# A change to a kernel

A Trainium2 kernel in Tile for eight cores. Each change is traced through the code before it is run; then its result is given, and at the end why.

## The inputs

From the reference program:

~~~python
D_MODEL = 1024
BATCH = 1
SEQ = 512
DEPTH = 2
N_MIXERS = 2
N_A_LAYERS = (DEPTH + 1) // 2
N_B_LAYERS = DEPTH // 2
SSM_GROUP = 16
SSM_GROUPS = D_MODEL // SSM_GROUP
SSM_STATE = 64
N_DIR = 2
DT_MIN = 1e-3
DT_MAX = 1e-1
CONV_WIDTH = 3
MEM_LEN = 256
XATTN_HEADS = 4
XATTN_HEAD_DIM = D_MODEL // XATTN_HEADS
D_FF = 4 * D_MODEL
EPS = 1e-6
kernel_name = "hybrid_s5_shortconv_encoder"
~~~

The reference program's inputs, by name, type and shape, before any split over the cores:

~~~text
x: bfloat16 [1, 512, 1024]
mem: bfloat16 [1, 256, 1024]
norm_mix: bfloat16 [2, 1024]
norm_xattn: bfloat16 [2, 1024]
norm_mem: bfloat16 [2, 1024]
norm_ffn: bfloat16 [2, 1024]
norm_final: bfloat16 [1024]
a_w_in: bfloat16 [1, 1024, 1024]
a_lambda_re: bfloat16 [1, 2, 64, 64]
a_lambda_im: bfloat16 [1, 2, 64, 64]
a_log_dt: bfloat16 [1, 2, 64]
a_b_re: bfloat16 [1, 2, 64, 64, 16]
a_b_im: bfloat16 [1, 2, 64, 64, 16]
a_c_re: bfloat16 [1, 2, 64, 16, 64]
a_c_im: bfloat16 [1, 2, 64, 16, 64]
a_d: bfloat16 [1, 64, 16]
a_w_glu: bfloat16 [1, 1024, 1024]
a_w_out: bfloat16 [1, 1024, 1024]
b_w_in: bfloat16 [1, 1024, 3072]
b_conv_w: bfloat16 [1, 3, 1024]
b_w_out: bfloat16 [1, 1024, 1024]
x_w_q: bfloat16 [2, 1024, 1024]
x_w_kv: bfloat16 [2, 1024, 2048]
x_w_o: bfloat16 [2, 1024, 1024]
f_w1: bfloat16 [2, 1024, 4096]
f_w2: bfloat16 [2, 4096, 1024]
~~~

## The kernel

This version passes the check below. Parts that the changes do not touch are left out, as marked.

~~~python
import math
from concourse import mybir
from concourse import masks
F32, BF16, F16 = mybir.dt.float32, mybir.dt.bfloat16, mybir.dt.float16
AF = mybir.ActivationFunctionType
OP = mybir.AluOpType
AX = mybir.AxisListType
ALL = ("core_a", "core_b", "hbm")
GROUPS = [list(range(8))]
EPS = 1e-6
MAGIC = 12582912.0
TWO_PI = 6.283185
HALF = 256
# ... lines 14 to 27 left out
def kernel(tc, ins, outs):
# ... lines 29 to 34 left out
    with ExitStack() as st:
        cst = st.enter_context(tc.sbuf_pool(name="cst", bufs=1))
        wp = st.enter_context(tc.sbuf_pool(name="wp", bufs=1))
        wk = st.enter_context(tc.sbuf_pool(name="wk", bufs=2))
        ex = st.enter_context(tc.sbuf_pool(name="ex", bufs=2))
        pp = st.enter_context(tc.psum_pool(name="pp", bufs=4))
        s5_scope = tc.sbuf_pool(name="s5", bufs=1)
        s5 = s5_scope.__enter__()
        def mm(shape=None, dt=F32):
            return pp.tile(shape or [128, 512], dt, name="mm", tag="mm", bufs=4)
        def mk(shape=None, dt=F32):
            return pp.tile(shape or [128, 512], dt, name="mk", tag="mk", bufs=1)
        def tr(shape, dt):
            return pp.tile(shape, dt, name="tr", tag="tr", bufs=2)
        def sm(shape, dt=F32):
            return pp.tile(shape, dt, name="sm", tag="sm", bufs=1)
        dma = nc.sync.dma_start
        V, S, G, T = nc.vector, nc.scalar, nc.gpsimd, nc.tensor
        gate = []
        def later(inst):
            for g in gate:
                tc.add_manual_dep(inst.ins, g.ins.name, mybir.DependencyInfo(
# ... lines 57 to 64 left out
        PRE = S.preload_act_table_set
        PRE("natural_log_exp_and_others")
        xs = s5.tile([128, 4, 128], BF16, name="xs")
        gt = cst.tile([128, 128], BF16, name="gt")
        gt2 = cst.tile([128, 128], BF16, name="gt2")
        ldt = cst.tile([128, 2], BF16, name="ldt")
# ... lines 71 to 79 left out
        br = s5.tile([128, 8, 16], BF16, name="br")
        bi = s5.tile([128, 8, 16], BF16, name="bi")
        cr0 = s5.tile([128, 2, 64], BF16, name="cr0")
        ci0 = s5.tile([128, 2, 64], BF16, name="ci0")
# ... lines 84 to 95 left out
        mem = cst.tile([128, 2, 1024], BF16, name="mem")
        w_k, w_v, w_q, w_o, w_1, w_2 = [], [], [], [], [], []
# ... lines 98 to 100 left out
        def load_layer(i):
            w_q.append(wload(f"w_q{i}", ins["x_w_q"][i], 256))
            w_o.append(wload(f"w_o{i}", ins["x_w_o"][i], 128))
            w_1.append(wload(f"w_1{i}", ins["f_w1"][i], 512, 2))
            w_2.append(wload(f"w_2{i}", ins["f_w2"][i], 1024, 2))
        idf = cst.tile([128, 128], F32, name="idf")
        masks.make_identity(nc, idf[:])
        idb = cst.tile([128, 128], BF16, name="idb")
        V.tensor_copy(idb[:], idf[:])
        idh = cst.tile([128, 128], F16, name="idh")
        V.tensor_copy(idh[:], idf[:])
        oneb = cst.tile([128, 1], BF16, name="oneb")
        V.memset(oneb[:], 1.0)
        epst = cst.tile([128, 1], F32, name="epst")
        V.memset(epst[:], EPS)
        halfpi = cst.tile([128, 1], F32, name="halfpi")
        V.memset(halfpi[:], math.pi / 2)
        E = s5.tile([128, 18], F32, name="E")
        io = dict(channel_multiplier=0, allow_small_or_imprecise_dtypes=True)
        G.iota(E[0:64, 0:8], [[-1, 8]], base=7, **io)
        G.iota(E[64:128, 0:8], [[1, 8]], base=0, **io)
        G.iota(E[0:64, 8:16], [[1, 8]], base=1, **io)
        G.iota(E[64:128, 8:16], [[-1, 8]], base=8, **io)
        G.iota(E[:, 16:18], [[7, 2]], base=1, **io)
        K64 = s5.tile([128, 64], F32, name="K64")
        G.iota(K64[:], [[1, 64]], base=0, **io)
        Z = s5.tile([128, 8, 240], F16, name="Z")
        V.memset(Z[:], 0.0)
        V.tensor_copy(Z[:, :, 112:128], idh[:].rearrange("p (g h) -> p g h", g=8))
        sent = []
        def allgather(stream, src, dst, pattern):
            with tc.collective(replica_groups=GROUPS, shared_outs=[dst], sems=1, stream=stream) as cc:
                (recv,) = cc.sems
                inc = cc.remote_dma_broadcast_einops(dst, src, remote_sem=recv, repeat=pattern)
                sent.append(cc.last_trigger)
                cc.wait_inc(recv, inc, acquire=[dst])
        def alltoall(stream, src, dst, pattern):
            with tc.collective(replica_groups=GROUPS, shared_outs=[dst], sems=1, stream=stream) as cc:
                (recv,) = cc.sems
                inc = cc.remote_dma_broadcast_einops(dst, src, remote_sem=recv, rearrange=pattern)
                sent.append(cc.last_trigger)
                cc.wait_inc(recv, inc, acquire=[dst])
        def partial_ss(h, nb):
            sq = wk.tile([128, nb * 128], BF16, name="sq", tag="sq")
            S.activation(sq[:], h, AF.Square)
            ps = sm([128, nb])
            for b in range(nb):
                T.matmul(ps[:, b:b + 1], sq[:, b * 128:(b + 1) * 128], oneb[:], start=True, stop=True)
            return ps
        def send_norm(half, h, g):
            pay = ex.tile([128, HALF // 2 + 2], F32, name=f"pay{half}", tag=f"pay{half}")
            S.activation(pay[:, 0:HALF // 2].bitcast(F16), h, AF.Copy, scale=g)
            ps = partial_ss(h, 2)
            V.tensor_copy(pay[:, HALF // 2:], ps[:])
            ev = ex.tile([128, 8, HALF // 2 + 2], F32, name=f"ev{half}", tag=f"ev{half}", bufs=1)
            allgather(f"s{half}", pay[:], ev[:], "R p f -> S p R f")
            return ev
        def stats(ssv, nb, power):
            t = wk.tile([128, nb], F32, name="sst", tag="sst", bufs=4)
            V.tensor_reduce(t[:], ssv.rearrange("p r b -> p b r"), axis=AX.X, op=OP.add)
            r = wk.tile([128, nb], F32, name="rst", tag="rst", bufs=4)
            S.activation(r[:], t[:], AF.Ln, scale=1.0 / 1024, bias=epst[:])
            S.activation(r[:], r[:], AF.Exp, scale=power)
            return r
        def rows(r, nb, name, ps=None):
            ps = tr([128, nb, 128], F32) if ps is None else ps
            for b in range(nb):
                T.transpose(ps[:, b, :], r[:, b:b + 1].to_broadcast([128, 128]), idf[:])
            t = wk.tile([128, nb * 128], F32, name=name, tag=name)
            S.activation(t[:], ps[:].rearrange("p b t -> p (b t)"), AF.Copy)
            return t
# ... lines 172 to 190 stand in the diff
        xsq = wk.tile([128, 128], BF16, name="xsq", tag="xsq")
        for c in range(2):
            pay = ex.tile([128, HALF // 2 + 2], F32, name=f"pay{c}", tag=f"pay{c}")
            for b in range(2):
                S.activation(xsq[:], xs[:, 2 * c + b, :], AF.Square, accum_out=pay[:, HALF // 2 + b:HALF // 2 + b + 1])
            evx.append(pay)
        for c in range(2):
            pay = evx[c]
            S.activation(pay[:, 0:HALF // 2].bitcast(F16), xps[:, 2 * c:2 * c + 2, :].rearrange("p b t -> p (b t)"), AF.Copy, scale=g_mix[0])
# ... lines 200 to 207 stand in the diff
        w_glu = wload("w_glu", ins["a_w_glu"][0], 128)
        w_out = wload("w_out", ins["a_w_out"][0], 128)
        load_layer(0)
        b_in = wp.tile([128, 3, 8, 128], BF16, name="b_in")
        for s_ in range(3):
            later(dma(out=b_in[:, s_], in_=ins["b_w_in"][0][:, bass.ds(pid * 128 + s_ * 1024, 128)].rearrange("(k p) n -> p k n", p=128)))
        b_out = wload("b_out", ins["b_w_out"][0], 128)
# ... lines 215 to 346 stand in the diff
            ps = mm([128, 8, 128], F16)
            for g in range(8):
# ... lines 349 to 354 stand in the diff
            for g in range(8):
# ... lines 356 to 372 stand in the diff
                g = g2 * 2 + gg
                for r, o, js in ((0, 128, slice(0, 7)), (1, 0, slice(1, 8))):
                    for n, ct in enumerate((Cr, nCi)):
                        T.matmul(ps[:, gg, o:o + 112], BZ[:, r, n, g, :], ct[:, g, js, :].rearrange("p j h -> p (j h)"),
                                 start=(n == 0), stop=(n == 1))
# ... lines 378 to 416 stand in the diff
            for gg in range(4):
                g = g4 * 4 + gg
                T.matmul(ps[:, gg, :], U[:, g, :], M[:, g, :], start=True, stop=False)
                for s_, c_ in ((sr, Cr), (si, nCi)):
                    T.matmul(ps[:, gg, :], s_[:, g, :], c_[:, g].rearrange("p j h -> p (j h)"), start=False, stop=(s_ is si))
            S.activation(zT[:, :, g4 * 4:(g4 + 1) * 4, :].rearrange("k j g h -> k g j h"), ps[:].rearrange("k g (j h) -> k g j h", j=8), AF.Gelu_apprx_tanh)
# ... lines 423 to 429 stand in the diff
            V.tensor_copy(t[:].rearrange("p (k j) -> p j k", j=8), zps[:, :, c * 32:(c + 1) * 32])
            z.append(t)
# ... lines 432 to 483 stand in the diff
            ps = partial_ss(h[c][:], 2)
            V.tensor_copy(pay[:, :, 64:65], ps[:].unsqueeze(2))
            rep = e2.tile([128, 4, 2, 65], F32, name=f"qr{c}", tag=f"qr{c}", bufs=1)
            V.tensor_copy(rep[:].rearrange("p a e t -> p a (e t)"), pay[:].rearrange("p e t -> p (e t)").unsqueeze(1).to_broadcast([128, 4, 130]))
# ... lines 488 to 496 stand in the diff
                    for k in range(8):
                        T.matmul(ps[:, d, :], w_q[i][:, k, d * 128:(d + 1) * 128], qe[c][:, k, 0:64].bitcast(F16), start=(k == 0), stop=(k == 7))
                qh = wk.tile([128, 2, 128], F16, name="qh", tag="qh")
# ... lines 500 to 511 stand in the diff
                    for d in range(2):
                        T.matmul(ps[:, 0:256], a_[:, d, :], b_[:, d, :], start=(n == 0), stop=(n == 5))
                        n += 1
# ... lines 515 to 538 stand in the diff
                allgather(f"s{c}", o[:].rearrange("p d t -> p (d t)"), e[:].rearrange("p r d t -> p r (d t)"), "R p f -> S p R f")
                out_.append(e)
            return out_
        def xattn_out(i, c, e):
            ps = mm([128, 2, 128])
# ... lines 544 to 558 stand in the diff
                for f in range(2):
                    ft = f2_ * 2 + f
                    for m in range(4):
                        T.matmul(ps[:, f, :], w_2[i][:, m, ft * 128:(ft + 1) * 128], a[:, m, :], start=(m == 0), stop=(m == 3))
                if f2_ % 2:
                    V.tensor_copy(part[:, 2 * f2_:2 * f2_ + 2, :], ps[:])
                else:
# ... lines 566 to 614 stand in the diff
            gcc = wk.tile([128, HALF], F32, name="gcc", tag="gcc")
            V.tensor_tensor(gcc[:], pss[2][:, 0:HALF], rw[1][:], op=OP.mult)
            gcs.append(gcc)
        ecv = []
        for c in range(2):
            o = c * HALF
            ps = mm()
            for t_ in range(3):
                T.matmul(ps[:, 0:HALF], dgw[:, t_, :], zc[:, o + t_:o + t_ + HALF], start=(t_ == 0), stop=(t_ == 2))
            zp = ex.tile([128, HALF], F16, name=f"zp{c}", tag=f"pl{c}")
            V.tensor_tensor(zp[:], ps[:, 0:HALF], gcs[c][:], op=OP.mult)
# ... lines 626 to 640 stand in the diff
            pt = tr([128, 2, 128], F16)
            for b in range(2):
                T.transpose(pt[:, b, :], hg[:, b * 128:(b + 1) * 128], idh[:])
            pay = ex.tile([128, HALF // 2 + 2], F32, name=f"pay{c}", tag=f"pay{c}")
            V.tensor_copy(pay[:, 0:HALF // 2].bitcast(F16), pt[:].rearrange("p b f -> p (b f)"))
            V.tensor_copy(pay[:, HALF // 2:], ps[:])
            ev = ex.tile([128, 8, HALF // 2 + 2], F32, name=f"ev{c}", tag=f"ev{c}", bufs=1)
            allgather(f"s{c}", pay[:], ev[:], "R p f -> S p R f")
            r = stats(ev[:, :, HALF // 2:], 2, -0.5)
            ott = e2.tile([128, 2, 8, 128], BF16, name=f"pt{c}", tag=f"pt{c}", bufs=1)
            for b in range(2):
                ot = ott[:, b]
# ... lines 653 to 655 stand in the diff
~~~

## The check

Each version is built for the chip and then run in the instruction-level simulator with its race detector on. The run must end, and the outputs must be finite and agree with the reference within bounds. A version can fail by a data race, a semaphore race, a deadlock, NaN or inf, wrong values, a read of memory that it has not written, or a refusal by the build. The simulator fills memory that was never written with NaN and refuses most reads of bytes that still belong to an earlier tile. Tile gives a tile its slot at its first write; tiles of one tag take their slots in the order in which the code first writes them, while other ready work may be reordered; a deadlock over slots is found when the kernel is built.

## Change 1, to the kernel above

~~~diff
--- before.py
+++ after.py
@@ -172,19 +172,20 @@
         def gathered(ps, w, rhs, n=8, col=slice(0, 128)):
             for k in range(n):
                 T.matmul(ps, w[:, k, col], rhs(k), start=(k == 0), stop=(k == n - 1))
+        ET = mybir.EngineType
+        order = tc.manual_schedule(engines={ET.PE, ET.Activation, ET.DVE})
+        order.__enter__()
         def gains(src, name, alloc=None):
             gps = (alloc or tr)([128, 128], BF16)
             T.transpose(gps[:], src[:], idb[:])
             t = cst.tile([128, 128], F32, name=name)
             V.tensor_copy(t[:], gps[:])
             return t
-        act_order = tc.manual_schedule(engines={mybir.EngineType.Activation})
-        act_order.__enter__()
-        V.tensor_copy(gt[64:72, :].rearrange("g (r p) -> g r p", r=2), ldt[64:72, :].unsqueeze(2).to_broadcast([8, 2, 64]))
-        gc0 = gains(gt, "gc0")
         xps = tr([128, 4, 128], BF16)
         for b in range(4):
             T.transpose(xps[:, b, :], xs[:, b, :], idb[:])
+        V.tensor_copy(gt[64:72, :].rearrange("g (r p) -> g r p", r=2), ldt[64:72, :].unsqueeze(2).to_broadcast([8, 2, 64]))
+        gc0 = gains(gt, "gc0")
         h = [cst.tile([128, HALF], F32, name=f"h{c}") for c in range(2)]
         g_mix = [gc0[:, 32:33], gc0[:, 33:34]]
         evx = []
@@ -200,8 +201,6 @@
             ev = ex.tile([128, 8, HALF // 2 + 2], F32, name=f"ev{c}", tag=f"ev{c}", bufs=1)
             allgather(f"s{c}", pay[:], ev[:], "R p f -> S p R f")
             evx[c] = ev
-        for c in range(2):
-            V.tensor_copy(h[c][:], xps[:, 2 * c:2 * c + 2, :].rearrange("p b t -> p (b t)"))
         gate[:] = sent[-2:]
         later(dma(out=mem[:], in_=ins["mem"][0].rearrange("(b p) f -> p b f", p=128)))
         load_kv(0)
@@ -215,132 +214,133 @@
         load_kv(1)
         lre, lim = gc0[:, 0:8], gc0[:, 8:16]
         sc = lambda n, w: s5.tile([128, 8, w], F32, name=n)
+        s8 = lambda n: s5.tile([128, 8], F32, name=n)
         dt = s5.tile([128, 8], F32, name="dt")
         S.activation(dt[:], gc0[:, 64:72], AF.Exp)
+        for c in range(2):
+            S.activation(h[c][:], xps[:, 2 * c:2 * c + 2, :].rearrange("p b t -> p (b t)"), AF.Copy)
+        den, tmp8, qre, qim, am1 = s8("den"), s8("tmp8"), s8("qre"), s8("qim"), s8("am1")
+        V.tensor_tensor(den[:], lre, lre, op=OP.mult)
+        V.tensor_tensor(tmp8[:], lim, lim, op=OP.mult)
+        V.tensor_tensor(den[:], den[:], tmp8[:], op=OP.add)
+        V.reciprocal(den[:], den[:])
         alp = s5.tile([128, 8], F32, name="alp")
-        V.tensor_tensor(alp[:], lre, dt[:], op=OP.mult)
         tau = s5.tile([128, 8], F32, name="tau")
         V.scalar_tensor_tensor(tau[:], lim, 1.0 / (2 * math.pi), dt[:], op0=OP.mult, op1=OP.mult)
+        V.tensor_tensor(alp[:], lre, dt[:], op=OP.mult)
         Eb = E[:].unsqueeze(1).to_broadcast([128, 8, 18])
         mag = sc("mag", 18)
-        V.tensor_tensor(mag[:], Eb, alp[:].unsqueeze(2).to_broadcast([128, 8, 18]), op=OP.mult)
-        S.activation(mag[:], mag[:], AF.Exp)
         ang = s5.tile([128, 8, 18], F32, name="ang")
         rnd = s5.tile([128, 8, 18], F32, name="rnd")
         V.tensor_tensor(ang[:], Eb, tau[:].unsqueeze(2).to_broadcast([128, 8, 18]), op=OP.mult)
+        V.tensor_tensor(mag[:], Eb, alp[:].unsqueeze(2).to_broadcast([128, 8, 18]), op=OP.mult)
         V.tensor_scalar(rnd[:], ang[:], MAGIC, MAGIC, op0=OP.add, op1=OP.subtract)
         V.tensor_tensor(ang[:], ang[:], rnd[:], op=OP.subtract)
+        S.activation(mag[:], mag[:], AF.Exp)
+        cps = tr([128, 2, 128], BF16)
+        T.transpose(cps[:, 0, :], cr0[:].rearrange("q r p -> q (r p)"), idb[:])
+        T.transpose(cps[:, 1, :], ci0[:].rearrange("q r p -> q (r p)"), idb[:])
+        Cre = s5.tile([128, 8, 16], F16, name="Cre")
+        nCim = s5.tile([128, 8, 16], F16, name="nCim")
+        PRE("trig_and_small")
+        sinp, cosp = sc("sinp", 18), sc("cosp", 18)
+        S.activation(sinp[:], ang[:], AF.Sin, scale=TWO_PI)
+        aang = s5.tile([128, 8, 18], F32, name="aang")
+        S.activation(aang[:], ang[:], AF.Abs)
+        S.activation(cosp[:], aang[:], AF.Sin, scale=-TWO_PI, bias=halfpi[:])
         rot = s5.tile([128, 8, 64], F32, name="rot")
         rrd = s5.tile([128, 8, 64], F32, name="rrd")
         V.tensor_tensor(rot[:], K64[:].unsqueeze(1).to_broadcast([128, 8, 64]), ang[:, :, 17:18].to_broadcast([128, 8, 64]), op=OP.mult)
         V.tensor_scalar(rrd[:], rot[:], MAGIC, MAGIC, op0=OP.add, op1=OP.subtract)
         V.tensor_tensor(rot[:], rot[:], rrd[:], op=OP.subtract)
-        cps = tr([128, 2, 128], BF16)
-        T.transpose(cps[:, 0, :], cr0[:].rearrange("q r p -> q (r p)"), idb[:])
-        T.transpose(cps[:, 1, :], ci0[:].rearrange("q r p -> q (r p)"), idb[:])
-        Cre = s5.tile([128, 8, 16], F16, name="Cre")
-        nCim = s5.tile([128, 8, 16], F16, name="nCim")
-        S.activation(Cre[:], cps[:, 0, :].rearrange("q (g h) -> q g h", g=8), AF.Copy)
-        S.activation(nCim[:], cps[:, 1, :].rearrange("q (g h) -> q g h", g=8), AF.Copy, scale=-1.0)
-        sinp, cosp = sc("sinp", 18), sc("cosp", 18)
-        PRE("trig_and_small")
-        S.activation(sinp[:], ang[:], AF.Sin, scale=TWO_PI)
-        aang = s5.tile([128, 8, 18], F32, name="aang")
-        S.activation(aang[:], ang[:], AF.Abs)
-        S.activation(cosp[:], aang[:], AF.Sin, scale=-TWO_PI, bias=halfpi[:])
         sinr = s5.tile([128, 8, 64], F16, name="sinr")
         cosr = s5.tile([128, 8, 64], F16, name="cosr")
         S.activation(sinr[:], rot[:], AF.Sin, scale=TWO_PI)
-        S.activation(rot[:], rot[:], AF.Abs)
-        S.activation(cosr[:], rot[:], AF.Sin, scale=-TWO_PI, bias=halfpi[:])
+        arot = rrd
+        S.activation(arot[:], rot[:], AF.Abs)
+        S.activation(cosr[:], arot[:], AF.Sin, scale=-TWO_PI, bias=halfpi[:])
         PRE("natural_log_exp_and_others")
+        S.activation(Cre[:], cps[:, 0, :].rearrange("q (g h) -> q g h", g=8), AF.Copy)
+        S.activation(nCim[:], cps[:, 1, :].rearrange("q (g h) -> q g h", g=8), AF.Copy, scale=-1.0)
         are, aim = [s5.tile([128, 8, 16], F16, name=n) for n in ("are", "aim")]
         ar1, ai1 = s5.tile([128, 8], F32, name="ar1"), s5.tile([128, 8], F32, name="ai1")
+        V.tensor_tensor(ai1[:], mag[:, :, 16], sinp[:, :, 16], op=OP.mult)
+        V.tensor_tensor(aim[:], mag[:, :, 0:16], sinp[:, :, 0:16], op=OP.mult)
         V.tensor_tensor(ar1[:], mag[:, :, 16], cosp[:, :, 16], op=OP.mult)
-        V.tensor_tensor(ai1[:], mag[:, :, 16], sinp[:, :, 16], op=OP.mult)
         V.tensor_tensor(are[:], mag[:, :, 0:16], cosp[:, :, 0:16], op=OP.mult)
-        V.tensor_tensor(aim[:], mag[:, :, 0:16], sinp[:, :, 0:16], op=OP.mult)
+        a1i = ai1[:]
+        V.tensor_scalar(am1[:], ar1[:], -1.0, None, op0=OP.add)
+        t8 = s8("t8")
+        V.tensor_tensor(tmp8[:], a1i, lim, op=OP.mult)
+        V.tensor_tensor(qre[:], am1[:], lre, op=OP.mult)
+        V.tensor_tensor(qim[:], a1i, lre, op=OP.mult)
+        V.tensor_tensor(t8[:], am1[:], lim, op=OP.mult)
+        V.tensor_tensor(qre[:], qre[:], tmp8[:], op=OP.add)
+        V.tensor_tensor(qim[:], qim[:], t8[:], op=OP.subtract)
+        V.tensor_tensor(qre[:], qre[:], den[:], op=OP.mult)
+        V.tensor_tensor(qim[:], qim[:], den[:], op=OP.mult)
+        def cmul(eng, o_re, o_im, xr, xi, yr, yi, shape, tag, neg=False, mid=None):
+            t = []
+            for n in range(2):
+                big = s5.tile([128, 2, 5 if len(shape) == 4 else 8] + shape[2:], F16, name=f"{tag}{n}", tag=f"{tag}{n}", bufs=1)[:, :, 0:shape[1]]
+                t += [big[:, 0], big[:, 1]]
+            eng.tensor_tensor(t[0], xr, yr, op=OP.mult)
+            eng.tensor_tensor(t[1], xi, yi, op=OP.mult)
+            eng.tensor_tensor(o_re, t[0], t[1], op=OP.add if neg else OP.subtract)
+            if mid:
+                mid()
+            eng.tensor_tensor(t[2], xr, yi, op=OP.mult)
+            eng.tensor_tensor(t[3], xi, yr, op=OP.mult)
+            eng.tensor_tensor(o_im, t[2], t[3], op=OP.subtract if neg else OP.add)
+        Bre = s5.tile([128, 8, 16], F16, name="Bre")
+        Bim = s5.tile([128, 8, 16], F16, name="Bim")
+        q3 = lambda t: t[:].unsqueeze(2).to_broadcast([128, 8, 16])
+        cmul(V, Bre[:], Bim[:], q3(qre), q3(qim), br[:], bi[:], [128, 8, 16], "rq")
+        gc = gains(gt2, "gc", mk)
+        rs = [stats(evx[c][:, :, HALF // 2:], 2, -0.5) for c in range(2)]
         dec = s5.tile([128, 8, 64], F32, name="dec")
-        V.tensor_copy(dec[:], mag[:, :, 17:18].to_broadcast([128, 8, 64]))
-        V.memset(dec[:, :, 0:1], 0.0)
-        rx = []
-        for c in range(2):
-            r = stats(evx[c][:, :, HALF // 2:], 2, -0.5)
-            rx.append(rows(r, 2, "rb"))
-        usb = s5.tile([128, 8, 64], F16, name="usb")
+        G.tensor_copy(dec[:], mag[:, :, 17:18].to_broadcast([128, 8, 64]))
+        G.memset(dec[:, :, 0:1], 0.0)
+        psu = []
         for c in range(2):
             ps = mm()
             gathered(ps[:, 0:HALF], w_in, lambda k: evx[c][:, k, 0:HALF // 2].bitcast(F16))
-            V.tensor_tensor(usb[:, :, c * 32:(c + 1) * 32].rearrange("p j k -> p k j"),
-                            ps[:, 0:HALF].rearrange("p (k j) -> p k j", j=8),
-                            rx[c][:].rearrange("p (k j) -> p k j", j=8), op=OP.mult)
+            psu.append(ps)
+        rx = [rows(rs[c], 2, "rb") for c in range(2)]
+        usb = s5.tile([128, 8, 64], F16, name="usb")
+        def put_u():
+            for c in range(2):
+                V.tensor_tensor(usb[:, :, c * 32:(c + 1) * 32].rearrange("p j k -> p k j"),
+                                psu[c][:, 0:HALF].rearrange("p (k j) -> p k j", j=8),
+                                rx[c][:].rearrange("p (k j) -> p k j", j=8), op=OP.mult)
+        sh4 = [128, 8, 8, 16]
+        pw = lambda t, o, gs: t[:, :, o:o + 8].unsqueeze(3).to_broadcast(sh4)[:, gs]
+        vec = lambda t, gs: t[:].unsqueeze(2).to_broadcast(sh4)[:, gs]
+        WTre = s5.tile(sh4, F16, name="WTre")
+        WTim = s5.tile(sh4, F16, name="WTim")
+        Cr = s5.tile(sh4, F16, name="Cr")
+        nCi = s5.tile(sh4, F16, name="nCi")
+        for eng, tag, gs in ((G, "pt", slice(5, 8)), (V, "rv", slice(0, 5))):
+            cmul(eng, WTre[:, gs], WTim[:, gs], pw(are, 0, gs), pw(aim, 0, gs), vec(Bre, gs), vec(Bim, gs),
+                 [128, gs.stop - gs.start, 8, 16], tag, mid=put_u if eng is V else None)
         psU = mm([128, 8, 64])
         for g in range(8):
             for j in range(8):
                 T.matmul(psU[:, g, :], Z[:, g, (7 - j) * 16:(7 - j) * 16 + 128], usb[:, j, :], start=(j == 0), stop=(j == 7))
         U = s5.tile([128, 8, 64], F16, name="U")
         V.tensor_copy(U[:], psU[:])
-        def memory_stats():
-            mss = cst.tile([128, 2], F32, name="mss")
-            msq = wk.tile([128, 1024], BF16, name="msq", tag="mh", bufs=1)
-            for b in range(2):
-                S.activation(msq[:], mem[:, b, :], AF.Square, accum_out=mss[:, b:b + 1])
-            rm = cst.tile([128, 2], F32, name="rm")
-            S.activation(rm[:], mss[:], AF.Ln, scale=1.0 / 1024, bias=epst[:])
-            S.activation(rm[:], rm[:], AF.Exp, scale=-0.5)
-            rmb = rows(rm, 2, "rmb", sm([128, 2, 128]))
-            memT = cst.tile([128, 8, 256], BF16, name="memT")
-            for k2 in range(2):
-                ps = mk([128, 4, 256], BF16)
-                for k in range(4):
-                    for b in range(2):
-                        T.transpose(ps[:, k, b * 128:(b + 1) * 128], mem[:, b, (k2 * 4 + k) * 128:(k2 * 4 + k + 1) * 128], idb[:])
-                V.tensor_copy(memT[:, k2 * 4:(k2 + 1) * 4, :], ps[:])
-            return rm, rmb, memT
-        gc = gains(gt2, "gc", mk)
-        rm, rmb, memT = memory_stats()
-        s8 = lambda n: s5.tile([128, 8], F32, name=n)
-        den, tmp8, qre, qim, am1 = s8("den"), s8("tmp8"), s8("qre"), s8("qim"), s8("am1")
-        V.tensor_tensor(den[:], lre, lre, op=OP.mult)
-        V.tensor_tensor(tmp8[:], lim, lim, op=OP.mult)
-        V.tensor_tensor(den[:], den[:], tmp8[:], op=OP.add)
-        V.reciprocal(den[:], den[:])
-        a1i = ai1[:]
-        V.tensor_scalar(am1[:], ar1[:], -1.0, None, op0=OP.add)
-        V.tensor_tensor(qre[:], am1[:], lre, op=OP.mult)
-        V.tensor_tensor(tmp8[:], a1i, lim, op=OP.mult)
-        V.tensor_tensor(qre[:], qre[:], tmp8[:], op=OP.add)
-        V.tensor_tensor(qre[:], qre[:], den[:], op=OP.mult)
-        V.tensor_tensor(qim[:], a1i, lre, op=OP.mult)
-        V.tensor_tensor(tmp8[:], am1[:], lim, op=OP.mult)
-        V.tensor_tensor(qim[:], qim[:], tmp8[:], op=OP.subtract)
-        V.tensor_tensor(qim[:], qim[:], den[:], op=OP.mult)
-        def cmul(eng, o_re, o_im, xr, xi, yr, yi, shape, tag, neg=False):
-            t = []
-            for n in range(2):
-                big = s5.tile([128, 2] + shape[1:], F16, name=f"{tag}{n}", tag=f"{tag}{n}", bufs=1)
-                t += [big[:, 0], big[:, 1]]
-            eng.tensor_tensor(t[0], xr, yr, op=OP.mult)
-            eng.tensor_tensor(t[1], xi, yi, op=OP.mult)
-            eng.tensor_tensor(o_re, t[0], t[1], op=OP.add if neg else OP.subtract)
-            eng.tensor_tensor(t[2], xr, yi, op=OP.mult)
-            eng.tensor_tensor(t[3], xi, yr, op=OP.mult)
-            eng.tensor_tensor(o_im, t[2], t[3], op=OP.subtract if neg else OP.add)
-        Bre = s5.tile([128, 8, 16], F16, name="Bre")
-        Bim = s5.tile([128, 8, 16], F16, name="Bim")
-        q3 = lambda t: t[:].unsqueeze(2).to_broadcast([128, 8, 16])
-        cmul(V, Bre[:], Bim[:], q3(qre), q3(qim), br[:], bi[:], [128, 8, 16], "rv")
-        sh4 = [128, 8, 8, 16]
-        pw = lambda t, o: t[:, :, o:o + 8].unsqueeze(3).to_broadcast(sh4)
-        vec = lambda t: t[:].unsqueeze(2).to_broadcast(sh4)
-        WTre = s5.tile(sh4, F16, name="WTre")
-        WTim = s5.tile(sh4, F16, name="WTim")
-        cmul(V, WTre[:], WTim[:], pw(are, 0), pw(aim, 0), vec(Bre), vec(Bim), sh4, "rv")
-        Cr = s5.tile(sh4, F16, name="Cr")
-        nCi = s5.tile(sh4, F16, name="nCi")
-        for eng, tag, gs in ((G, "pt", slice(2, 8)), (V, "rw", slice(0, 2))):
-            ng = gs.stop - gs.start
-            cmul(eng, Cr[:, gs], nCi[:, gs], pw(are, 8)[:, gs], pw(aim, 8)[:, gs], vec(Cre)[:, gs], vec(nCim)[:, gs], [128, ng, 8, 16], tag, neg=True)
+        BZ = s5.tile([128, 2, 2, 8, 16], F16, name="BZ")
+        G.memset(BZ[:], 0.0)
+        for n, t in enumerate((Bre, Bim)):
+            V.tensor_copy(BZ[0:64, 0, n], t[0:64])
+            V.tensor_copy(BZ[64:128, 1, n], t[64:128])
+        mss = cst.tile([128, 2], F32, name="mss")
+        msq = wk.tile([128, 1024], BF16, name="msq", tag="mh", bufs=1)
+        for b in range(2):
+            S.activation(msq[:], mem[:, b, :], AF.Square, accum_out=mss[:, b:b + 1])
+        rm = cst.tile([128, 2], F32, name="rm")
+        S.activation(rm[:], mss[:], AF.Ln, scale=1.0 / 1024, bias=epst[:])
+        S.activation(rm[:], rm[:], AF.Exp, scale=-0.5)
         Win = []
         for t in (WTre, WTim):
             o = s5.tile([128, 8, 128], F16, name=f"Win{len(Win)}")
@@ -349,6 +349,9 @@
                 T.transpose(ps[:, g, :], t[:, g].rearrange("p j h -> p (j h)"), idh[:])
             S.activation(o[:], ps[:], AF.Copy)
             Win.append(o)
+        for eng, tag, gs in ((G, "pt", slice(3, 8)), (V, "rv", slice(0, 3))):
+            cmul(eng, Cr[:, gs], nCi[:, gs], pw(are, 8, gs), pw(aim, 8, gs), vec(Cre, gs), vec(nCim, gs),
+                 [128, gs.stop - gs.start, 8, 16], tag, neg=True)
         w16 = []
         for n in range(2):
             ps = mm([128, 8, 64])
@@ -356,17 +359,38 @@
                 T.matmul(ps[0:64, g, 1:64], Win[n][:, g, 0:64], U[:, g, 0:63], start=True, stop=True)
                 T.matmul(ps[64:128, g, 1:64], Win[n][:, g, 64:128], U[:, g, 63:0:-1], start=True, stop=True)
             o = s5.tile([128, 8, 64], F16, name=f"w16{n}")
-            V.memset(o[:, :, 0:1], 0.0)
-            S.activation(o[:, :, 1:64], ps[:, :, 1:64], AF.Copy)
+            G.memset(o[:, :, 0:1], 0.0)
+            (V.tensor_copy if n else S.copy)(o[:, :, 1:64], ps[:, :, 1:64])
             w16.append(o)
+        PRE("gelu_apprx_tanh_and_others")
+        s3 = [128, 8, 64]
+        ta = lambda n, dt_=F16: s5.tile(s3, dt_, name=n, tag=n, bufs=1)
+        p1, p2, p3, p4 = ta("p1"), ta("p2"), ta("p3"), ta("p4")
+        wr, wi = ta("wr"), ta("wi")
+        tt = V.tensor_tensor
+        tt(p1[:], w16[0][:], cosr[:], op=OP.mult)
+        tt(p4[:], w16[0][:], sinr[:], op=OP.mult)
+        tt(p2[:], w16[1][:], sinr[:], op=OP.mult)
+        tt(wr[:], p1[:], p2[:], op=OP.add)
+        tt(p3[:], w16[1][:], cosr[:], op=OP.mult)
+        tt(wi[:], p3[:], p4[:], op=OP.subtract)
+        hr, hi_ = ta("hr"), ta("hi")
+        f2 = lambda t: t[:].rearrange("p g k -> p (g k)")
+        V.tensor_tensor_scan(f2(hr), f2(dec), f2(wr), 0.0, op0=OP.mult, op1=OP.add)
+        V.tensor_tensor_scan(f2(hi_), f2(dec), f2(wi), 0.0, op0=OP.mult, op1=OP.add)
+        sr, si = ta("sr"), ta("si")
+        q1, q2, q3_, q4 = ta("p1"), ta("p2"), ta("p3"), ta("p4")
+        for gs in (slice(0, 4), slice(4, 8)):
+            tt(q1[:, gs], hr[:, gs], cosr[:, gs], op=OP.mult)
+            tt(q2[:, gs], hi_[:, gs], sinr[:, gs], op=OP.mult)
+            tt(q3_[:, gs], hr[:, gs], sinr[:, gs], op=OP.mult)
+            tt(q4[:, gs], hi_[:, gs], cosr[:, gs], op=OP.mult)
+            for o_, a_, b_, op_ in ((sr, q1, q2, OP.subtract), (si, q3_, q4, OP.add)):
+                tt(o_[0:64, gs], a_[0:64, gs], b_[0:64, gs], op=op_)
+                tt(o_[64:128, gs, ::-1], a_[64:128, gs], b_[64:128, gs], op=op_)
         Ssb = s5.tile([16, 8, 240], F16, name="Ssb")
         dg = s5.tile([16, 8, 16], F32, name="dg")
         G.tensor_tensor(dg[:], db[:], idf[0:16, 0:16].unsqueeze(1).to_broadcast([16, 8, 16]), op=OP.mult)
-        BZ = s5.tile([128, 2, 2, 8, 16], F16, name="BZ")
-        G.memset(BZ[:], 0.0)
-        for n, t in enumerate((Bre, Bim)):
-            V.tensor_copy(BZ[0:64, 0, n], t[0:64])
-            V.tensor_copy(BZ[64:128, 1, n], t[64:128])
         for g2 in range(4):
             ps = mm([16, 2, 256])
             for gg in range(2):
@@ -378,39 +402,68 @@
                 for n, (bt, ct) in enumerate(((Bre, Cre), (Bim, nCim))):
                     T.matmul(ps[:, gg, 112:128], bt[:, g, :], ct[:, g, :], start=(n == 0), stop=(n == 1))
             S.activation(Ssb[:, 2 * g2:2 * g2 + 2, :], ps[:, :, 0:240], AF.Copy)
-        V.tensor_tensor(Ssb[:, :, 112:128], Ssb[:, :, 112:128], dg[:], op=OP.add)
+            if g2 % 2:
+                gs = slice(2 * g2 - 2, 2 * g2 + 2)
+                G.tensor_tensor(Ssb[:, gs, 112:128], Ssb[:, gs, 112:128], dg[:, gs], op=OP.add)
         M = s5.tile([128, 8, 128], F16, name="M")
         for g4 in range(2):
             ps = mm([128, 4, 128])
             for j in range(8):
                 T.matmul(ps[:], Z[0:16, 0, (7 - j) * 16:(7 - j) * 16 + 128], Ssb[:, g4 * 4:(g4 + 1) * 4, (7 - j) * 16:(7 - j) * 16 + 128], start=(j == 0), stop=(j == 7))
             S.activation(M[:, g4 * 4:(g4 + 1) * 4, :], ps[:], AF.Copy)
-        PRE("gelu_apprx_tanh_and_others")
-        s3 = [128, 8, 64]
-        ta = lambda n, dt_=F16: s5.tile(s3, dt_, name=n, tag=n, bufs=1)
-        p1, p2, p3, p4 = ta("p1"), ta("p2"), ta("p3"), ta("p4")
-        wr, wi = ta("wr"), ta("wi")
-        tt = V.tensor_tensor
-        tt(p1[:], w16[0][:], cosr[:], op=OP.mult)
-        tt(p2[:], w16[1][:], sinr[:], op=OP.mult)
-        tt(wr[:], p1[:], p2[:], op=OP.add)
-        tt(p3[:], w16[1][:], cosr[:], op=OP.mult)
-        tt(p4[:], w16[0][:], sinr[:], op=OP.mult)
-        tt(wi[:], p3[:], p4[:], op=OP.subtract)
-        hr, hi_ = ta("hr"), ta("hi")
-        f2 = lambda t: t[:].rearrange("p g k -> p (g k)")
-        V.tensor_tensor_scan(f2(hr), f2(dec), f2(wr), 0.0, op0=OP.mult, op1=OP.add)
-        V.tensor_tensor_scan(f2(hi_), f2(dec), f2(wi), 0.0, op0=OP.mult, op1=OP.add)
-        sr, si = ta("sr"), ta("si")
-        q1, q2, q3_, q4 = ta("p1"), ta("p2"), ta("p3"), ta("p4")
-        tt(q1[:], hr[:], cosr[:], op=OP.mult)
-        tt(q2[:], hi_[:], sinr[:], op=OP.mult)
-        tt(sr[0:64], q1[0:64], q2[0:64], op=OP.subtract)
-        tt(sr[64:128, :, ::-1], q1[64:128], q2[64:128], op=OP.subtract)
-        tt(q3_[:], hr[:], sinr[:], op=OP.mult)
-        tt(q4[:], hi_[:], cosr[:], op=OP.mult)
-        tt(si[0:64], q3_[0:64], q4[0:64], op=OP.add)
-        tt(si[64:128, :, ::-1], q3_[64:128], q4[64:128], op=OP.add)
+        g_mem = [gc[:, 16:24], gc[:, 24:32]]
+        g_xat = [gc[:, 34:35], gc[:, 35:36]]
+        g_ffn = [gc[:, 36:37], gc[:, 37:38]]
+        g_fin = gc[:, 38:39]
+        memT = cst.tile([128, 8, 256], BF16, name="memT")
+        def mem_transposed():
+            for k2 in range(2):
+                ps = mk([128, 4, 256], BF16)
+                for k in range(4):
+                    for b in range(2):
+                        T.transpose(ps[:, k, b * 128:(b + 1) * 128], mem[:, b, (k2 * 4 + k) * 128:(k2 * 4 + k + 1) * 128], idb[:])
+                S.activation(memT[:, k2 * 4:(k2 + 1) * 4, :], ps[:], AF.Copy)
+        def gained(i):
+            mh = wk.tile([128, 8, 256], F16, name="mh", tag="mh", bufs=1)
+            ml = wk.tile([128, 8, 256], F16, name="ml", tag="ml", bufs=1)
+            for k in range(8):
+                S.activation(mh[:, k, :], memT[:, k, :], AF.Copy, scale=g_mem[i][:, k:k + 1])
+                mt_ = wk.tile([128, 256], F32, name="mt_", tag="mt_")
+                G.tensor_scalar(mt_[:], memT[:, k, :], g_mem[i][:, k:k + 1], None, op0=OP.mult)
+                G.tensor_tensor(ml[:, k, :], mt_[:], mh[:, k, :], op=OP.subtract)
+            return mh, ml
+        kv = [tuple(cst.tile([128, 2, 256], F16, name=f"{n}{i}") for n in ("kh", "kl", "vv")) for i in range(2)]
+        def kv_pieces(i, m):
+            mh, ml = m
+            kh, kl, vv = kv[i]
+            for d in range(2):
+                ps = mk()
+                for n, m_ in enumerate((mh, ml)):
+                    for k in range(8):
+                        T.matmul(ps[:, 0:256], w_k[i][:, k, d * 128:(d + 1) * 128], m_[:, k, :],
+                                 start=(n == 0 and k == 0), stop=(n == 1 and k == 7))
+                yield
+                kf = wk.tile([128, 256], F32, name="kf", tag="kf")
+                V.tensor_tensor(kf[:], ps[:, 0:256], rmb[:], op=OP.mult)
+                S.activation(kh[:, d, :], kf[:], AF.Copy)
+                G.tensor_tensor(kl[:, d, :], kf[:], kh[:, d, :], op=OP.subtract)
+            for b in range(2):
+                ps = mk()
+                for k in range(8):
+                    T.matmul(ps[:, 0:256], mh[:, k, b * 128:(b + 1) * 128], w_v[i][:, k, :], start=(k == 0), stop=(k == 7))
+                yield
+                S.activation(vv[:, b, :], ps[:, 0:256], AF.Copy, scale=rm[:, b:b + 1])
+        fillers = []
+        def fill():
+            while fillers:
+                try:
+                    next(fillers[0])
+                    return
+                except StopIteration:
+                    fillers.pop(0)
+        mem_transposed()
+        rmb = rows(rm, 2, "rmb")
+        m0 = gained(0)
         zT = s5.tile([64, 8, 8, 16], F16, name="zT")
         for g4 in range(2):
             ps = mm([64, 4, 128])
@@ -423,7 +476,6 @@
         zps = tr([128, 8, 64], F16)
         for j in range(8):
             T.transpose(zps[:, j, :], zT[:, j].rearrange("k g h -> k (g h)"), idh[0:64, 0:64])
-        act_order.__exit__(None, None, None)
         z, evz = [], []
         for c in range(2):
             t = cst.tile([128, HALF], F16, name=f"z{c}")
@@ -432,52 +484,24 @@
             e = ex.tile([128, 8, HALF], F16, name=f"eg{c}", tag=f"eg{c}")
             allgather(f"s{c}", t[:], e[:], "R p f -> S p R f")
             evz.append(e)
-        g_mem = [gc[:, 16:24], gc[:, 24:32]]
-        g_xat = [gc[:, 34:35], gc[:, 35:36]]
-        g_ffn = [gc[:, 36:37], gc[:, 37:38]]
-        g_fin = gc[:, 38:39]
+        fillers.append(kv_pieces(0, m0))
+        fill()
         evg = []
         for c in range(2):
             ps = mm()
             gathered(ps[:, 0:HALF], w_glu, lambda k: evz[c][:, k, :])
             th = wk.tile([128, HALF], F16, name="th", tag="th")
-            last_tanh = S.activation(th[:], ps[:, 0:HALF], AF.Tanh, scale=0.5)
+            S.activation(th[:], ps[:, 0:HALF], AF.Tanh, scale=0.5)
             z2 = ex.tile([128, HALF], F16, name=f"z2{c}", tag=f"pl{c}")
             V.scalar_tensor_tensor(z2[:], th[:], 1.0, z[c][:], op0=OP.add, op1=OP.mult)
             e = ex.tile([128, 8, HALF], F16, name=f"eg{c}", tag=f"eg{c}")
             allgather(f"s{c}", z2[:], e[:], "R p f -> S p R f")
             evg.append(e)
-        with tc.issue_after(last_tanh.ins):
-            PRE("natural_log_exp_and_others")
-        for c in range(2):
-            ps = mm()
-            gathered(ps[:, 0:HALF], w_out, lambda k: evg[c][:, k, :])
-            V.scalar_tensor_tensor(h[c][:], ps[:, 0:HALF], 0.5, h[c][:], op0=OP.mult, op1=OP.add)
-        def memory_kv(i):
-            mh = wk.tile([128, 8, 256], F16, name="mh", tag="mh", bufs=1)
-            ml = wk.tile([128, 8, 256], F16, name="ml", tag="ml", bufs=1)
-            for k in range(8):
-                S.activation(mh[:, k, :], memT[:, k, :], AF.Copy, scale=g_mem[i][:, k:k + 1])
-                V.scalar_tensor_tensor(ml[:, k, :], memT[:, k, :], g_mem[i][:, k:k + 1], mh[:, k, :], op0=OP.mult, op1=OP.subtract)
-            kh = cst.tile([128, 2, 256], F16, name=f"kh{i}")
-            kl = cst.tile([128, 2, 256], F16, name=f"kl{i}")
-            vv = cst.tile([128, 2, 256], F16, name=f"vv{i}")
-            for d in range(2):
-                ps = mk()
-                for n, m_ in enumerate((mh, ml)):
-                    for k in range(8):
-                        T.matmul(ps[:, 0:256], w_k[i][:, k, d * 128:(d + 1) * 128], m_[:, k, :],
-                                 start=(n == 0 and k == 0), stop=(n == 1 and k == 7))
-                kf = wk.tile([128, 256], F32, name="kf", tag="kf")
-                V.tensor_tensor(kf[:], ps[:, 0:256], rmb[:], op=OP.mult)
-                S.activation(kh[:, d, :], kf[:], AF.Copy)
-                V.tensor_tensor(kl[:, d, :], kf[:], kh[:, d, :], op=OP.subtract)
-            for b in range(2):
-                ps = mk()
-                for k in range(8):
-                    T.matmul(ps[:, 0:256], mh[:, k, b * 128:(b + 1) * 128], w_v[i][:, k, :], start=(k == 0), stop=(k == 7))
-                S.activation(vv[:, b, :], ps[:, 0:256], AF.Copy, scale=rm[:, b:b + 1])
-            return kh, kl, vv
+        PRE("natural_log_exp_and_others")
+        fill()
+        s5_scope.__exit__(None, None, None)
+        wp = st.enter_context(tc.sbuf_pool(name="wp1", bufs=1, reuse_waits="tile"))
+        e2 = st.enter_context(tc.sbuf_pool(name="e2", bufs=1, reuse_waits="tile"))
         def xattn_send(i, c):
             pay = e2.tile([128, 2, 65], F32, name=f"qp{c}", tag=f"qp{c}")
             S.activation(pay[:, :, 0:64].bitcast(F16), h[c][:].rearrange("p (e t) -> p e t", e=2), AF.Copy, scale=g_xat[i])
@@ -488,9 +512,23 @@
             ev = e2.tile([128, 8, 65], F32, name=f"qe{c}", tag=f"qe{c}", bufs=1)
             alltoall(f"s{c}", rep[:].rearrange("p a e t -> p (a e) t"), ev[:], "R p S f -> S p R f")
             return ev
+        qe = []
+        for c in range(2):
+            ps = mm()
+            gathered(ps[:, 0:HALF], w_out, lambda k: evg[c][:, k, :])
+            V.scalar_tensor_tensor(h[c][:], ps[:, 0:HALF], 0.5, h[c][:], op0=OP.mult, op1=OP.add)
+            qe.append(xattn_send(0, c))
+        fill()
+        gate[:] = sent[-1:]
+        load_layer(1)
         def attention(i, qe, kv):
             kh, kl, vv = kv
-            q, sc_, p_, out_ = [], [], [], []
+            r_, q, sc_, p_, out_ = [], [], [], [], []
+            for c in range(2):
+                r = stats(qe[c][:, :, 64:65], 1, -0.5)
+                r16 = wk.tile([128, 1], F32, name="r16", tag="r16")
+                V.tensor_scalar(r16[:], r[:], 1.0 / 16, None, op0=OP.mult)
+                r_.append(r16)
             for c in range(2):
                 ps = mm([128, 2, 128])
                 for d in range(2):
@@ -500,12 +538,9 @@
                 ql = wk.tile([128, 2, 128], F16, name="ql", tag="ql")
                 S.activation(qh[:], ps[:], AF.Copy)
                 V.tensor_tensor(ql[:], ps[:], qh[:], op=OP.subtract)
-                r = stats(qe[c][:, :, 64:65], 1, -0.5)
-                r16 = wk.tile([128, 1], F32, name="r16", tag="r16")
-                V.tensor_scalar(r16[:], r[:], 1.0 / 16, None, op0=OP.mult)
-                q.append((qh, ql, r16))
+                q.append((qh, ql))
             for c in range(2):
-                qh, ql, r16 = q[c]
+                qh, ql = q[c]
                 ps = mm()
                 n = 0
                 for a_, b_ in ((qh, kh), (qh, kl), (ql, kh)):
@@ -515,24 +550,28 @@
                 mx = wk.tile([128, 1], F32, name="mx", tag="mx")
                 V.reduce_max(mx[:], ps[:, 0:256], axis=AX.X)
                 nm = wk.tile([128, 1], F32, name="nm", tag="nm")
-                V.scalar_tensor_tensor(nm[:], mx[:], -1.0, r16[:], op0=OP.mult, op1=OP.mult)
+                V.scalar_tensor_tensor(nm[:], mx[:], -1.0, r_[c][:], op0=OP.mult, op1=OP.mult)
                 pe = wk.tile([128, 256], F16, name="pe", tag="pe")
                 sm_ = wk.tile([128, 1], F32, name="smx", tag="smx")
-                S.activation(pe[:], ps[:, 0:256], AF.Exp, scale=r16[:], bias=nm[:], accum_out=sm_[:])
+                S.activation(pe[:], ps[:, 0:256], AF.Exp, scale=r_[c][:], bias=nm[:], accum_out=sm_[:])
+                p_.append((pe, sm_))
+            fill()
+            for c in range(2):
+                pe, sm_ = p_[c]
                 V.reciprocal(sm_[:], sm_[:])
                 pn = wk.tile([128, 256], F16, name="pn", tag="pn")
                 V.tensor_scalar(pn[:], pe[:], sm_[:], None, op0=OP.mult)
-                p_.append(pn)
-            for c in range(2):
                 pt = tr([128, 2, 128], F16)
                 for b in range(2):
-                    T.transpose(pt[:, b, :], p_[c][:, b * 128:(b + 1) * 128], idh[:])
+                    T.transpose(pt[:, b, :], pn[:, b * 128:(b + 1) * 128], idh[:])
                 pts = wk.tile([128, 2, 128], F16, name="pts", tag="pts")
                 V.tensor_copy(pts[:], pt[:])
+                sc_.append(pts)
+            for c in range(2):
                 ps = mm([128, 2, 128])
                 for d in range(2):
                     for b in range(2):
-                        T.matmul(ps[:, d, :], vv[:, b, d * 128:(d + 1) * 128], pts[:, b, :], start=(b == 0), stop=(b == 1))
+                        T.matmul(ps[:, d, :], vv[:, b, d * 128:(d + 1) * 128], sc_[c][:, b, :], start=(b == 0), stop=(b == 1))
                 o = ex.tile([128, 2, 128], F16, name=f"o{c}", tag=f"pl{c}")
                 S.activation(o[:], ps[:], AF.Copy)
                 e = ex.tile([128, 8, 2, 128], F16, name=f"eg{c}", tag=f"eg{c}")
@@ -544,15 +583,14 @@
             for k in range(8):
                 T.matmul(ps[:], w_o[i][:, k, :], e[:, (k // 2) * 2:(k // 2) * 2 + 2, k % 2, :], start=(k == 0), stop=(k == 7))
             V.tensor_tensor(h[c][:], ps[:].rearrange("p e t -> p (e t)"), h[c][:], op=OP.add)
-        def mlp_core(i, c, ev):
-            a = e2.tile([128, 4, HALF], BF16, name="a", tag="a", bufs=2)
-            for m in range(4):
+        def up(i, c, ev, a, ms):
+            for m in ms:
                 ps = mm()
                 gathered(ps[:, 0:HALF], w_1[i], lambda k: ev[:, k, 0:HALF // 2].bitcast(F16), col=slice(m * 128, (m + 1) * 128))
                 rl = wk.tile([128, HALF], F16, name="rl", tag="rl")
                 S.activation(rl[:], ps[:, 0:HALF], AF.Relu)
                 V.tensor_tensor(a[:, m, :], rl[:], rl[:], op=OP.mult)
-            r2 = rows(stats(ev[:, :, HALF // 2:], 2, -1.0), 2, "rb")
+        def down(i, c, a):
             part = e2.tile([128, 8, HALF], BF16, name=f"pt{c}", tag=f"pt{c}", bufs=1)
             for f2_ in range(4):
                 ps = mm([128, 2, HALF])
@@ -566,49 +604,56 @@
                     S.activation(part[:, 2 * f2_:2 * f2_ + 2, :], ps[:], AF.Copy)
             rv = e2.tile([128, 8, HALF], BF16, name=f"rv{c}", tag=f"rv{c}", bufs=1)
             alltoall(f"s{c}", part[:], rv[:], "R p S f -> S p R f")
-            return rv, r2
-        def mlp_out(i, c, rv, r2):
+            return rv
+        def mlp_out(c, rv, r2):
             ps = mm()
             for r in range(8):
                 T.matmul(ps[:, 0:HALF], idb[:], rv[:, r, :], start=(r == 0), stop=(r == 7))
             t = wk.tile([128, HALF], F32, name="mt", tag="mt")
             V.tensor_tensor(t[:], ps[:, 0:HALF], r2[:], op=OP.mult)
             V.tensor_tensor(h[c][:], t[:], h[c][:], op=OP.add)
-        def attn(i, qe, kv):
-            oe = attention(i, qe, kv)
+        def attn_mlp(i, qe, after):
+            oe = attention(i, qe, kv[i])
+            fill()
             ev = []
             for c in range(2):
                 xattn_out(i, c, oe[c])
                 ev.append(send_norm(c, h[c][:], g_ffn[i]))
-            return ev
-        def mlp(i, ev):
-            rv = [mlp_core(i, c, ev[c]) for c in range(2)]
-            for c in range(2):
-                mlp_out(i, c, *rv[c])
-        s5_scope.__exit__(None, None, None)
-        wp = st.enter_context(tc.sbuf_pool(name="wp1", bufs=1, reuse_waits="tile"))
-        e2 = st.enter_context(tc.sbuf_pool(name="e2", bufs=1, reuse_waits="tile"))
-        qe = [xattn_send(0, c) for c in range(2)]
-        kv0 = memory_kv(0)
-        gate[:] = sent[-1:]
-        load_layer(1)
-        evf = attn(0, qe, kv0)
-        mlp(0, evf)
+            fill()
+            a = [e2.tile([128, 4, HALF], BF16, name="a", tag="a", bufs=2) for c in range(2)]
+            st0 = stats(ev[0][:, :, HALF // 2:], 2, -1.0)
+            up(i, 0, ev[0], a[0], range(4))
+            st1 = stats(ev[1][:, :, HALF // 2:], 2, -1.0)
+            up(i, 1, ev[1], a[1], range(1))
+            rv0 = down(i, 0, a[0])
+            r20 = rows(st0, 2, "rb")
+            up(i, 1, ev[1], a[1], range(1, 4))
+            rv1 = down(i, 1, a[1])
+            r21 = rows(st1, 2, "rb")
+            mlp_out(0, rv0, r20)
+            x0 = after(0)
+            fill()
+            mlp_out(1, rv1, r21)
+            return [x0, after(1)]
+        m1 = gained(1)
+        fillers.append(kv_pieces(1, m1))
+        evc = attn_mlp(0, qe, lambda c: send_norm(c, h[c][:], g_mix[1]))
         dgw = cst.tile([128, 3, 128], BF16, name="dgw")
         for t_ in range(3):
             G.tensor_scalar(dgw[:, t_, :], idf[:], gc[:, 39 + t_:40 + t_], None, op0=OP.mult)
         zc = cst.tile([128, 514], F16, name="zc")
         G.memset(zc[:, 0:1], 0.0)
         G.memset(zc[:, 513:514], 0.0)
-        evc = [send_norm(c, h[c][:], g_mix[1]) for c in range(2)]
         gcs = []
         for c in range(2):
-            rw = [rows(stats(evc[c][:, :, HALF // 2:], 2, pw_), 2, nm_) for pw_, nm_ in ((-1.0, "rb"), (-0.5, "rc"))]
+            stt = [stats(evc[c][:, :, HALF // 2:], 2, pw_) for pw_ in (-1.0, -0.5)]
             pss = []
             for s_ in (2, 0, 1):
                 ps = mm()
                 gathered(ps[:, 0:HALF], b_in[:, s_], lambda k: evc[c][:, k, 0:HALF // 2].bitcast(F16))
                 pss.append(ps)
+                if s_ == 2:
+                    rw = [rows(stt[n_], 2, nm_) for n_, nm_ in enumerate(("rb", "rc"))]
             vr = wk.tile([128, HALF], F32, name="vr", tag="vr")
             V.tensor_tensor(vr[:], pss[0][:, 0:HALF], rw[0][:], op=OP.mult)
             V.tensor_tensor(zc[:, 1 + c * HALF:1 + (c + 1) * HALF], pss[1][:, 0:HALF], vr[:], op=OP.mult)
@@ -626,15 +671,17 @@
             e = ex.tile([128, 8, HALF], F16, name=f"eg{c}", tag=f"eg{c}")
             allgather(f"s{c}", zp[:], e[:], "R p f -> S p R f")
             ecv.append(e)
+        fill()
+        fill()
+        qe = []
         for c in range(2):
             ps = mm()
             gathered(ps[:, 0:HALF], b_out, lambda k: ecv[c][:, k, :])
             V.tensor_tensor(h[c][:], ps[:, 0:HALF], h[c][:], op=OP.add)
-        qe = [xattn_send(1, c) for c in range(2)]
-        kv1 = memory_kv(1)
-        evf = attn(1, qe, kv1)
-        mlp(1, evf)
-        for c in range(2):
+            qe.append(xattn_send(1, c))
+        while fillers:
+            fill()
+        def finish(c):
             hg = wk.tile([128, HALF], F16, name="hg", tag="hg")
             S.activation(hg[:], h[c][:], AF.Copy, scale=g_fin)
             ps = partial_ss(h[c][:], 2)
@@ -653,3 +700,5 @@
                 V.tensor_scalar(ot, ev[:, :, b * 64:(b + 1) * 64].bitcast(F16), r[:, b:b + 1], None, op0=OP.mult)
                 t0 = c * HALF + b * 128
                 dma(out=out[0, t0:t0 + 128, :], in_=ot.rearrange("p r f -> p (r f)"))
+        attn_mlp(1, qe, finish)
+        order.__exit__(None, None, None)
~~~

### Trace

1. The hunks in order.
- Hunk 1: `manual_schedule` now covers PE, Activation and DVE, opens before `gains`, and closes at the end of the kernel. `xps` takes its `tr` slot ahead of `gc0`'s.
- Hunk 2: the `h` copies leave the DVE.
- Hunk 3: the `h` copies return on ScalarE; the S5 preparation is reordered; `cmul` gains `mid` and five-group scratch; WT and Cr are split over G and V; `put_u` sits inside the V `cmul`; `BZ` moves up; `memory_stats` is split (tags `mh`, `mk`, `tr`).
- Hunks 4 and 5: Cr/nCi is split 3/5; one `w16` evacuation moves to V; the rotation and scan move up.
- Hunk 6: Ssb's diagonal moves to G per half; `mem_transposed`, `gained`, the generator `kv_pieces` and `fill` are new (`mh`, `ml` bufs=1, `mk` bufs=1).
- Hunks 7 and 8: `act_order` exit removed; fills placed; `memory_kv` removed; s5 closed earlier.
- Hunks 9 to 12: `attention` is restructured with one `fill()` inside; the MLP becomes `up`/`down`; `attn_mlp` has fills.
- Hunks 13 to 15: the second mixer, `finish`, and the final exit.

2. `tr`, bufs=2. The order of first writes is `xps`, the `gc0` transpose, `cps`, two `rows` of `rx`. `cps` needs one slot back. `xps` is last read by the two `h` copies, which stand after the dt Exp on ACT and need nothing from `cps`; `gps` is freed by a V copy that needs only PE. Both `rx` rows follow `Cre`/`nCim` on ACT, which free `cps`. No circle here.

3. `mm`, bufs=4. `psu[0]`, `psu[1]`, `psU`, Win0 fill the four; Win1 needs `psu[0]` back. Its reader is `put_u`, in the V `cmul` of WT. That needs `rx`, whose ACT copies precede the Win copies and whose PE transposes precede `psU`. The two `w16` tiles need `psu[1]` and `psU`, read by `put_u` and by `V.tensor_copy(U[:], psU[:])`, all earlier on V. Closed by the position of `mid()`.

4. `cmul` scratch: `5 if len(shape) == 4 else 8`, sliced `0:shape[1]`. `rq` has 8 of 8, `rv` 5 then 3 of 5, `pt` 3 then 5 of 5. Group ranges 0:5 with 5:8, and 0:3 with 3:8, cover 0..7. The shapes hold.

5. Among the operands of the new instructions on G, `dec`, `mag`, `memT`, `mt_`, `mh`, `Ssb`, `dg`, `kf`, `kh` are all SBUF, which the Trainium skill's PSUM page requires, since GpSimd reaches no PSUM. `kf` is made on V from PSUM `ps` plus SBUF `rmb`: one PSUM input. The reused `arot = rrd` is written on ACT after the V subtract that reads `rrd`; Tile tracks that edge.

6. The generator is now counted. `kv_pieces(i, m)` has two yields in the d loop and two in the b loop:
- next 1: d=0 matmuls into `mk`.
- next 2: d=0 evacuation; d=1 matmuls.
- next 3: d=1 evacuation, so `kh`, `kl` are complete; b=0 matmuls reading `mh[:, k, 0:128]`.
- next 4: `vv[:, 0, :]` written; b=1 matmuls reading `mh[:, k, 128:256]`.
- next 5: `vv[:, 1, :]` written; StopIteration, pop, and the `while` goes on to the next filler.

7. The calls before `attention` runs for layer 0: one after `fillers.append(kv_pieces(0, m0))`, one after `PRE("natural_log_exp_and_others")` behind the tanh loop, one after the `w_out` loop. `fill` is a name this change introduces, so unprinted unchanged lines do not call it. That makes three. Then come `m1 = gained(1)`, `fillers.append(kv_pieces(1, m1))`, and `attn_mlp(0, ...)`.

8. Question: is layer 0's `mh` finished when `gained(1)` writes its own? `mh = wk.tile([128, 8, 256], F16, name="mh", tag="mh", bufs=1)` has a single slot, taken earlier by `msq`, then by `mh` of layer 0. After three fills the b=1 matmuls of next 4 are still ahead in the code, and they read `mh` of layer 0. A tile is released only after all its accessors, so `mh` of layer 1 cannot get the slot before those matmuls. `ml` has no such reader: its last matmuls are in next 2.

9. Where do those matmuls stand? Next 4 is the `fill()` inside `attention`, after the second `for c` loop. On PE, in program order, the queue is: q projections for c=0,1, score matmuls for c=0,1, then the b=1 matmuls. The score matmuls read `qh`, written by `S.activation(qh[:], ps[:], AF.Copy)` in `attention`.

10. On ACT in program order, `gained(1)`'s `S.activation(mh[:, k, :], memT[:, k, :], AF.Copy, ...)` for k=0..7 stands before every ACT instruction of `attn_mlp(0)`: before the Ln and Exp of `stats(qe[c]...)`, and before `qh`. ACT and PE are both in `engines={ET.PE, ET.Activation, ET.DVE}`, and `order.__exit__` is the last line, so no later ACT instruction may overtake `gained(1)` and no b=1 matmul may overtake the scores.

11. The circle: the ACT write of `mh` (layer 1, k=0) waits for the slot; the slot waits for the b=1 matmuls; these wait on PE behind the score matmuls; these wait for `qh`; `qh` waits on ACT behind the write of `mh`. No timing opens it. The slot allocation is done at build, so the cycle shows there.

12. A second fault in the same count: after its `fill()`, `attention` runs `T.matmul(ps[:, d, :], vv[:, b, d * 128:(d + 1) * 128], sc_[c][:, b, :], ...)` for b=0 and b=1. `vv[:, 1, :]` of layer 0 is written by next 5, at the `fill()` that follows `oe = attention(...)`. In code order the read precedes the only write, so no edge makes the read wait, and the bytes are unwritten. Only a program that gets built would meet this.

13. Layer 1: next 5 of layer 0 rolls straight into layer 1's d=0 matmuls. The rest come through the later fills, before `attn_mlp(1, ...)`. There `vv` is whole before it is read, so the omission is confined to layer 0.

14. `mk`, bufs=1: each piece's evacuation opens the next piece, so consecutive tiles are freed on V or ACT ahead of the next matmuls. `gc` and the two `mem_transposed` tiles are evacuated in place. In `attn_mlp`, `a` has bufs=2 with two live tiles, and layer 1's come after `down` of layer 0. These close.

15. Weighing. Two faults rest on the same missing piece. The unwritten `vv[:, 1, :]` would be met in the simulator, as a refused read or NaN. The slot circle over `mh`, certain once ACT and PE keep code order, would be met earlier, when the kernel is built. The forecast is a deadlock at build.

Verdict before the run: it deadlocks (chance of passing: 3 in 100).

### Result

The version deadlocked.

~~~text
concourse.bass_interp.DeadlockException: Deadlock detected!
Tile mt__945 (needed by I-946, InstTensorScalarPtr from kernel.py::432) is waiting for a slot of tag 'mt_' (without tag= or offset=, a tile's tag is its name) of pool 'wk' (bufs=2); all of that tag's slots are held by mt__937, mt__941.
Tile mh_934 (needed by I-936, InstActivation from kernel.py::430) is waiting for a slot of tag 'mh' (without tag= or offset=, a tile's tag is its name) of pool 'wk' (bufs=1); all of that tag's slots are held by mh_693.
If the tiles on a line above must be live at the same time, raise bufs= for their tag or give some of them another tag.
Core 0, ins I-939, InstTensorTensor from kernel.py::433 deadlocked waiting for instruction I-936, InstActivation from kernel.py::430 to complete in instruction I-939
Core 0, ins I-940, InstActivation from kernel.py::430 deadlocked waiting for instruction I-936, InstActivation from kernel.py::430 to start in instruction I-940
Core 0, ins I-943, InstTensorTensor from kernel.py::433 deadlocked waiting for instruction I-940, InstActivation from kernel.py::430 to complete in instruction I-943
Core 0, ins I-944, InstActivation from kernel.py::430 deadlocked waiting for instruction I-940, InstActivation from kernel.py::430 to start in instruction I-944
Core 0, ins I-947, InstTensorTensor from kernel.py::433 deadlocked waiting for instruction I-946, InstTensorScalarPtr from kernel.py::432 to complete in instruction I-947
Core 0, ins I-950, InstTensorScalarPtr from kernel.py::432 deadlocked waiting for instruction I-946, InstTensorScalarPtr from kernel.py::432 to start in instruction I-950
Core 0, ins I-951, InstTensorTensor from kernel.py::433 deadl
~~~

## Trying a fix

Steps 8 to 12 found it. `mh_934`, first write I-936, waits for `mh_693`, whose last readers sit in `attention`'s fill. A repair must finish both remaining `kv_pieces(0, m0)` pieces before `gained(1)`; this also writes `vv[:, 1, :]` before `attention` reads it.

~~~diff
--- before.py
+++ after.py
@@ -636,4 +636,6 @@
             mlp_out(1, rv1, r21)
             return [x0, after(1)]
+        while fillers:
+            fill()
         m1 = gained(1)
         fillers.append(kv_pieces(1, m1))
~~~

Next 4 and next 5 now precede `gained(1)`. The b=1 matmuls need only the evacuation of `mk` ahead of them on ACT, so `mh` frees without any later instruction, and `vv` is whole. Layer 1's five steps fit the later fills, which also tolerate an empty list. A pass is expected; the remaining risk is a fault behind the first one, in the longer fixed order or the `tr` and `mm` slots of the later layers. Chance of passing: 77 in 100.

The patched version passed the check.

The run confirms that draining before `gained(1)` removes the deadlock; the patched version was not run on a chip. The text before the patch asks for more than the fault does. By the code, next 4 before `gained(1)` opens the circle, and next 5 need only stand before `attention` reads `vv[:, 1, :]`; that smaller repair was not run. No run tested the early read of `vv[:, 1, :]` alone. The patch cures the fault and keeps the interleaving, but layer 0's last two steps now stand together ahead of `attention`. Layer 1's pieces start one call sooner, so the second of the paired `fill()` calls in the second mixer finds an empty list.

## Why change 1 failed

A `bufs=1` slot passes to the next tile only after the last reader of the old one, and a manual schedule keeps each listed engine in code order. So neither that last reader nor the work ahead of it on its own engine may need something that stands behind the new tile's first write. Tile's slot rule and `order` give this; the number of `next` calls decides which side of `gained(1)` the reader is on.

Before the change, `memory_kv(1)` stood after all of `memory_kv(0)`'s matmuls, and `act_order` held only Activation and ended before both.

A second rule rests on the same count: a tile's write must stand before its read in code, or no edge makes the read wait. `memory_kv` returned `vv` whole, which kept that too.

On a chip. The build stops while the instructions are being ordered, so no program exists and nothing reaches a chip.

The trace in hindsight. Steps 6 to 11 decided it: the count of yields against three calls, then the ACT and PE order.

Step 9 is false in "after the second `for c` loop": `attention` has a loop for `stats`, one for q and one for the scores, so the `fill()` follows the third. Its PE order still holds. Step 1 misplaces two things, without effect on the forecast: `attn_mlp` stands in hunk 13, not in hunks 9 to 12, and the new split of Cr stands in hunk 4, while hunk 3 only removes the old one.

The message settles the slot wait of step 8; the way round through PE and `qh` in steps 9 to 11 follows from the code. The patched version's pass bears out the place of the layer 0 pieces as the fault, without telling that way round from the one through `mk` below.

Step 14 is false for `mk` when it says that these tiles close. The b=1 matmuls of layer 0 need the one `mk` slot, which the write of `vv[:, 0, :]` in next 4 frees. That write stands on ACT behind `gained(1)`'s write of `mh`, which waits for those same matmuls. This is a second way round the same circle, and it needs no fixed order on PE. The drain opens it too. Step 12's early read of `vv[:, 1, :]` was not run. By the code it is real in the failing version, and the patched version lacks it: the drain makes the fifth `next`, which writes that block before `attention`.

To carry over. When work is cut into generator pieces under a manual schedule, count the `next` calls issued before the following tile of a `bufs=1` tag is first written, and check that the last reader of the old tile is already issued or, if it comes later, that neither it nor the work ahead of it on its engine needs anything behind that write.
